# A change to a kernel

A Trainium2 kernel in raw Bass. Each change is traced through the code before it is run; then its result is given, and at the end why.

## The inputs

From the reference program:

~~~python
D_MODEL = 2048
BATCH = 1
SEQ = 512
DEPTH = 1
SB_HEADS = 8
SB_HEAD_DIM = 128
SB_WIDTH = SB_HEADS * SB_HEAD_DIM
SB_BLOCK = 128
HG_HEADS = 8
HG_KEY_DIM = 128
HG_VAL_DIM = 128
HG_K_WIDTH = HG_HEADS * HG_KEY_DIM
HG_V_WIDTH = HG_HEADS * HG_VAL_DIM
HG_CHUNK = 64
IN_COLS = 3 * SB_WIDTH + 2 * HG_K_WIDTH + 2 * HG_V_WIDTH + 2 * D_MODEL
D_FF = 5632
CONV_WIDTH = 3
EPS = 1e-6
kernel_name = "hybrid_stickbreaking_hgrn2_convffn"
_drawn_inputs = setup_inputs
def setup_inputs(seed: int = 0) -> dict:
    key = jax.random.key(seed)
    ks = jax.random.split(key, 16)
    f32 = jnp.float32
    nrm = lambda k, shape, s: jax.random.normal(k, shape, f32) * s
    return {
        "x": nrm(ks[0], (BATCH, SEQ, D_MODEL), 1.0),
        "g_mix": 1.0 + nrm(ks[1], (DEPTH, D_MODEL), 0.02),
        "w_in": nrm(ks[2], (DEPTH, D_MODEL, IN_COLS), D_MODEL ** -0.5),
        "g_q": 1.0 + nrm(ks[3], (DEPTH, SB_HEAD_DIM), 0.02),
        "g_k": 1.0 + nrm(ks[4], (DEPTH, SB_HEAD_DIM), 0.02),
        "lb_logits": nrm(ks[5], (DEPTH + 1, HG_K_WIDTH), 0.5),
        "g_hg_out": 1.0 + nrm(ks[6], (DEPTH, HG_VAL_DIM), 0.02),
        "p_a": nrm(ks[7], (DEPTH, SB_WIDTH, D_MODEL), SB_WIDTH ** -0.5),
        "p_b": nrm(ks[8], (DEPTH, HG_V_WIDTH, D_MODEL), HG_V_WIDTH ** -0.5),
        "w_o": nrm(ks[9], (DEPTH, D_MODEL, D_MODEL), D_MODEL ** -0.5),
        "g_ffn": 1.0 + nrm(ks[10], (DEPTH, D_MODEL), 0.02),
        "w_up": nrm(ks[11], (DEPTH, D_MODEL, 2 * D_FF), D_MODEL ** -0.5),
        "conv_w": nrm(ks[12], (DEPTH, CONV_WIDTH, 2 * D_FF), CONV_WIDTH ** -0.5),
        "conv_b": nrm(ks[13], (DEPTH, 2 * D_FF), 0.02),
        "w_down": nrm(ks[14], (DEPTH, D_FF, D_MODEL), D_FF ** -0.5),
    }
def setup_inputs(seed=0):
    import zlib
    import numpy as np
    out = dict(_drawn_inputs(seed))
    spreads = {}
    factors = {'g_mix': 4.102,
     'g_q': 28.393,
     'g_k': 26.674,
     'lb_logits': 2.908,
     'g_hg_out': 8.0,
     'g_ffn': 13.263,
     'conv_b': 13.085}
    for name, (base, spread) in spreads.items():
        noise = np.random.default_rng([zlib.crc32(name.encode()), seed]).standard_normal(out[name].shape)
        drawn = base * np.exp(spread * noise) if base else spread * noise
        out[name] = __import__('jax').numpy.asarray(drawn.astype(out[name].dtype))
    for name, factor in factors.items():
        out[name] = (out[name] * factor).astype(out[name].dtype)
    return out
~~~

## The kernel

This version passes the check below. Parts that the changes do not touch are left out, as marked.

~~~python
import numpy as np
import concourse.bass as bass
from concourse import mybir
F32 = mybir.dt.float32
F32R = mybir.dt.float32r
I32 = mybir.dt.int32
ALU = mybir.AluOpType
ACT = mybir.ActivationFunctionType
P = 128
SEQ = 512
DM = 2048
KT = DM // P
HEADS = 8
# ... lines 14 to 18 left out
UK = 8
UC = UK * P
WSLOTS = 4
# ... lines 22 to 26 left out
HEAD_UNITS = 14
HEAD_TILES = 7
HEADS_PER_BODY = 2
BODY1 = HEADS_PER_BODY * HEAD_UNITS
UNITS1 = HEADS * HEAD_UNITS
UNITS2 = 2 * KT
# ... lines 33 to 39 stand in the diff
START_P = START_G + 2 * GATE_TILES
START2 = START_P + PAIR_SLOTS
RAWS, PLACES = 3, 3
FOURTH = 11
START3 = START2 + UNITS2
START4 = START3 + UNITS3
HALF = SEQ // 2
KP = KT // 2
CYCLE = KP + GROUP
RING = 6
SC = 4 * P
WC = 7 * P
# ... lines 52 to 54 left out
XS = [(0, 1), (1, 2), (2, 3), (3, 4)] + [(k, k + 2) for k in range(4, KT, 2)]
WARM, HALVED = 14, 3
ROUNDED = 2
def feed_forward_slots():
# ... lines 59 to 74 left out
                ("down", [(c + 1, d - 1, GROUPS_F[10], False, True)])]
    slots += pair(8)
    slots += [("down", [whole(c, 11), whole(c + 1, 11)]) for c in range(0, 8, 2)]
# ... lines 78 to 84 stand in the diff
assert [t[1] for t in TABLE[:NPRE]] == [f for f in range(3) for _ in range(KP)] and NPRE % RING == 0
assert SLOTS == 528
DOWNS = sorted((d, c) for t in TABLE if t[0] == "down" for c, d, _, _, last in t[1] if last)
# ... lines 88 to 97 left out
WIDE_PAIRS = GATE_PAIRS
# ... lines 99 to 101 left out
TILES_G = HEADS * HEAD_TILES
# ... lines 103 to 105 left out
P_MIX, P_FFN, P_CONV = 0, KT, 2 * KT
P_LB0 = P_CONV + 2 * FT * 4
P_LB1 = P_LB0 + HEADS
P_GQ = P_LB1 + HEADS
P_GK, P_GH = P_GQ + 1, P_GQ + 2
# ... lines 111 to 117 stand in the diff
    return sum(raw_place(i) == raw_place(j) for i in range(j + 1))
class Steps:
    def __init__(self, eng, sem):
# ... lines 121 to 124 left out
    def wait(self, back=0):
        self.eng.wait_ge(self.sem, self.base + (self.n - back))
def build_program(nc, x_t, wstream, wgates, wslots, wfirst, params, out_t):
    gates_dram = nc.dram_tensor("gates_scratch", (KT, 2, P, SEQ), F32, kind="Internal").ap()
    sums_dram = nc.dram_tensor("sums_scratch", (NGATE + NPRE, P, WC), F32, kind="Internal").ap()
    base = (nc.sbuf_base + 63) // 64 * 64
    T = SEQ * 4
# ... lines 132 to 136 left out
    g_raw = [sb(f"g_raw{j}", WC, 4 * WC * j) for j in range(RAWS)]
# ... lines 138 to 142 left out
    R3 = R2 + KT * T
    R4 = R3 + KT * T
    u_both = sb("u_both", 2 * KT * SEQ, R1, F32R)
    u_hi, u_lo = u_both[:, 0:KT * SEQ], u_both[:, KT * SEQ:2 * KT * SEQ]
# ... lines 147 to 156 left out
    SP = NZ + 3 * P
# ... lines 158 to 169 left out
    kn_hi, kn_lo = (sb(n, 2 * P, 32 * 1024 + 2 * T + j * 8 * P, F32R) for j, n in enumerate(("kn_hi", "kn_lo")))
    assert 2 * T + 16 * P <= 8 * NP
    S = sb("S", NB * SEQ, at)
    cq = sb("cq", 6 * P, at + NB * T)
    kc = sb("kc", SEQ, at + NB * T + 4 * 6 * P)
    pre = sb("pre", SEQ, at + NB * T + 4 * 6 * P + T)
    suf = sb("suf", SEQ, at + NB * T + 4 * 6 * P + 2 * T)
    assert at + NB * T + 4 * 6 * P + 3 * T <= R4
    tile = [R4 + j * T for j in range(12)]
# ... lines 179 to 181 left out
    TOP = ROW[2]
    S_hi, S_lo = sb("S_hi", TOP, 40 * 1024, F32R), sb("S_lo", TOP, 40 * 1024 + 4 * TOP, F32R)
    v_hi2, v_lo2 = sb("v_hi2", 2 * P, 40 * 1024 + 8 * TOP, F32R), sb("v_lo2", 2 * P, tile[3], F32R)
# ... lines 185 to 191 stand in the diff
    g_parts = sb("g_parts", 2 * KT * SEQ, R1)
    g_out = [sb(f"g_out{j}", SEQ, tile[10 + j]) for j in range(2)]
    g_in = [sb(f"g_in{j}", 2 * SEQ, tile[2 * j]) for j in range(2)]
    xr = [sb(f"xr{j}", SEQ, tile[j]) for j in range(2)]
    hb = [sb(f"hb{j}", SEQ, tile[10 + j]) for j in range(2)]
    c0 = R4 + 12 * T
# ... lines 198 to 241 left out
    par = sb("par", NPAR, c0)
    c0 = (c0 + 4 * NPAR + 31) // 32 * 32
    lb = sb("lb", 4 * HEADS, c0)
    c0 += 16 * HEADS
# ... lines 246 to 250 left out
    ntri, nones, nmask = (sb(n, P, tile[j]) for j, n in enumerate(("ntri", "nones", "nmask")))
    banks = nc.alloc_psum_tensor("bank", [P, 8 * SEQ], F32)
    bank = [banks[:, j * SEQ:(j + 1) * SEQ] for j in range(8)]
    Z = bank[2:6]
    misc_a, misc_b = bank[6], bank[7]
    BANKS2, BANKS3 = [6, 7, 4, 5], [6, 7]
    sem = nc.alloc_semaphore
    w_in_slot = [sem(f"w_in_slot{j}") for j in range(WSLOTS)]
    g_raw_in = [sem(f"g_raw_in{j}") for j in range(RAWS + 1)]
    w_hi_ready, w_ready = sem("w_hi_ready"), sem("w_ready")
    unit_done = sem("unit_done")
    tile_out = sem("tile_out")
    par_mix_in, par_in = sem("par_mix_in"), sem("par_in")
    x_arrived = [sem(f"x_arrived{j}") for j in range(len(XS))]
# ... lines 265 to 271 left out
    sq_hi_ready, sq_ready, ssq_done, ms_ready, rs_ready = (
        sem("sq_hi_ready"), sem("sq_ready"), sem("ssq_done"), sem("ms_ready"), sem("rs_ready"))
# ... lines 274 to 278 left out
    mix_done, sig_ready, silu_done = sem("mix_done"), sem("sig_ready"), sem("silu_done")
    S_hi_ready, S_lo_ready, v_lo_ready = sem("S_hi_ready"), sem("S_lo_ready"), sem("v_lo_ready")
    xl_ready, lev_done, sel_ready, cross_ready = (
        sem("xl_ready"), sem("lev_done"), sem("sel_ready"), sem("cross_ready"))
    yb_ready, diagonal_taken = sem("yb_ready"), sem("diagonal_taken")
    prod_ready, prod_hi_ready, prod_lo_ready = sem("prod_ready"), sem("prod_hi_ready"), sem("prod_lo_ready")
    u_raw_ready, t_hi_ready, t_kp_ready = sem("u_raw_ready"), sem("t_hi_ready"), sem("t_kp_ready")
    gw_step, gw_sums, gate_step = sem("gw_step"), sem("gw_sums"), sem("gate_step")
# ... lines 287 to 299 left out
    p1_ready, up_out, first_out, a_ready, dve4_step = (
        sem("p1_ready"), sem("up_out"), sem("first_out"), sem("a_ready"), sem("dve4_step"))
# ... lines 302 to 313 left out
    def col(t, j):
        return t[:, bass.ds(j, 1)] if not isinstance(j, int) else t[:, j:j + 1]
# ... lines 316 to 342 left out
    def own_blocks(t):
        a = t[:, 4 * P:4 * P + 1]
        first = bass.AP(tensor=a.tensor, offset=a.offset, ap=[list(a.ap[0]), [3 * P, 2], [1, 2 * P]])
# ... lines 346 to 361 left out
        _, at_, width = KINDS[t - 1]
# ... lines 363 to 378 left out
    def gate_unit(k):
        return WSLOTS + START_P + KP * (k + 1)
# ... lines 381 to 394 left out
    with nc.Block() as block:
        @block.sync
        def _(sp_):
            def load_unit(n, slot):
                sp_.dma_start(w_raw[slot][:, :], wstream[n, :, :]
                              if isinstance(n, int) else wstream[bass.ds(n, 1), :, :]
                              .rearrange("o p c -> (o p) c")).then_inc(w_in_slot[slot], 16)
# ... lines 402 to 405 left out
            HC = UC // 2
            def load_half(n, half):
                here = slice(half * HC, (half + 1) * HC)
                sp_.dma_start(w_raw[n][:, here], wstream[n, :, here]).then_inc((half_in, w_in_slot)[half][n], 16)
            sp_.dma_start(par[:, 0:KT], params[:, 0:KT]).then_inc(par_mix_in, 16)
            load_half(0, 0)
            for e, (k0, k1) in enumerate(XS):
                sp_.dma_start(x_in[:, k0 * SEQ:k1 * SEQ], x_t[:, k0 * SEQ:k1 * SEQ]).then_inc(x_arrived[e], 16)
# ... lines 414 to 423 left out
            sp_.dma_start(par[:, KT:NPAR], params[:, KT:NPAR]).then_inc(par_in, 16)
            load_unit(3, 3)
            with sp_.Fori(1, START_P // WSLOTS) as r:
                for slot in range(WSLOTS):
                    sp_.wait_ge(unit_done, r * WSLOTS + (slot + 1))
                    load_unit(r * WSLOTS + slot, slot)
            for lane in range(LANES):
                sp_.wait_ge(sums_step[3][lane], 16 * (NGATE // LANES))
            for j in range(PAIR_SLOTS):
                raw = raw_place(j)
                if j == FOURTH:
                    sp_.wait_ge(t_kp_ready, KP)
                elif j < RAWS:
                    sp_.wait_ge(unit_done, WSLOTS + START_P - (3, 3, 2)[j])
# ... lines 438 to 447 stand in the diff
                else:
                    sp_.wait_ge(w_ready, START2)
                    sp_.wait_ge(unit_done, START2 + slot + 1)
                load_unit(START_P + slot, slot)
            with sp_.Fori(START2 // WSLOTS + 1, START4 // WSLOTS) as r:
                for slot in range(WSLOTS):
                    sp_.wait_ge(unit_done, r * WSLOTS + (slot + 1))
                    load_unit(r * WSLOTS + (slot - PAIR_SLOTS), slot)
            for lane in range(LANES):
                sp_.wait_ge(sums_step[3][lane], 16 * ((NGATE + NPRE) // LANES))
            for n in range(NPRE):
                if n < RING:
                    sp_.wait_ge(unit_done, WSLOTS + START4 - WSLOTS + min(n, WSLOTS - 1) + 1)
                else:
                    sp_.wait_ge(slot_done, n - RING + 1)
                sp_.dma_start(w4_raw[n % RING][:, :], sums_dram[NGATE + n, :, :]).then_inc(w4_in[n % RING], 16)
            with sp_.Fori(NPRE // RING, SLOTS // RING) as r:
                for ring in range(RING):
                    sp_.wait_ge(slot_done, r * RING + (ring + 1 - RING))
# ... lines 467 to 469 left out
            for e in range(d + 1 - STAGES, d + 1):
                _, done, value = stage_of(e)
                sp_.wait_ge(done, value)
            sp_.wait_ge(slot_done, SLOTS - RING)
            sp_.dma_start(part_sum[:, :], out_t[:, c * SEQ:]).then_inc(part_sum_in, 16)
            sp_.wait_ge(last_ready, 1)
            sp_.dma_start(out_t[:, c * SEQ:(c + 1) * SEQ], last_out[:, 0:SEQ]).then_inc(last_stored, 16)
            for half in range(2):
                at_ = SEQ + HALF * half
                sp_.wait_ge(last_ready, 2 + half)
                sp_.dma_start(out_t[:, c * SEQ + at_:c * SEQ + at_ + HALF],
                              last_out[:, at_:at_ + HALF]).then_inc(last_stored, 16)
            sp_.wait_ge(last_stored, 16 * 3)
        @block.gpsimd
        def _(pool):
# ... lines 485 to 511 left out
            def first_sums(stage_, batch):
                if stage_ > 0:
                    for lane in range(LANES):
                        pool.wait_ge(sums_step[stage_ - 1][lane], 16 * (BATCH // LANES) * (batch + 1))
                for n in range(batch * BATCH, (batch + 1) * BATCH):
# ... lines 517 to 519 left out
                    def at_(j, k=1):
                        return sums_dram[n, :, j * P:(j + k) * P]
                    if stage_ == 0:
                        pool.dma_start(sums_dram[n, :, :], wfirst[n, :, :]).then_inc(done, 16)
                    if stage_ == 1:
                        pool.dma_start(at_(S1, 2), at_(A22, 2), accum_op=ALU.add).then_inc(done, 16)
                    if stage_ == 2:
                        pool.dma_start(at_(S2), at_(S1), accum_op=ALU.add).then_inc(done, 16)
                    if stage_ == 3:
# ... lines 529 to 536 stand in the diff
            def load_gates(c, j):
                src = gates_dram[c, :, :, :] if isinstance(c, int) else \
                    gates_dram[bass.ds(c, 1), :, :, :].rearrange("o a p c -> (o a) p c")
                pool.dma_start(g_in[j][:, :].rearrange("p (a c) -> p a c", a=2),
                               src.rearrange("a p c -> p a c")).then_inc(gate_in[j], 16)
            for g in range(GATES):
                if g == GATES - 2:
                    for j in range(2):
                        pool.wait_ge(gate_stored[j], 16 * 2)
                    pool.wait_ge(unit_done, gate_unit(GATE_PAIRS - 1) - 1)
# ... lines 547 to 556 left out
            for j in range(2):
                pool.wait_ge(m_raw_ready, KT)
                pool.dma_start(xr[j][:, :], x_t[:, j * SEQ:(j + 1) * SEQ]).then_inc(xr_in[j], 16)
            with pool.Fori(0, KT // 2 - 1) as r:
                for j in range(2):
                    pool.wait_ge(tile_out, r * 2 + (2 + TILES3 + j + 1))
                    pool.dma_start(cols(out_t, r * 2 + j), hb[j][:, :]).then_inc(h_stored[j], 16)
                    pool.dma_start(xr[j][:, :], cols(x_t, r * 2 + (j + 2))).then_inc(xr_in[j], 16)
# ... lines 565 to 585 left out
        def _(act):
            steps = Steps(act, act_step)
            def split_hi(n, slot, arrived):
                act.wait_ge(w_in_slot[slot], arrived)
                act.wait_ge(unit_done, n + 1)
                act.activation(w_hi[slot][:, :], w_raw[slot][:, :], ACT.Copy).then_inc(w_hi_ready, 1)
# ... lines 592 to 604 left out
            HC = UC // 2
            def first_hi(n, half):
                here = slice(half * HC, (half + 1) * HC)
                act.wait_ge((half_in, w_in_slot)[half][n], 16)
                act.activation(w_hi[n][:, here], w_raw[n][:, here],
                               ACT.Copy).then_inc((half_hi, w_hi_ready)[half], 1)
# ... lines 611 to 615 left out
            for k in range(KT):
                for e, (k0, _) in enumerate(XS):
                    if k == k0:
                        act.wait_ge(x_arrived[e], 16)
                act.activation(cols(u_hi, k), cols(x_in, k), ACT.Copy,
                               scale=col(par, P_MIX + k)).then_inc(u_hi_ready, 1)
# ... lines 622 to 639 left out
            act.activation(lb[:, 0:2 * HEADS], lb[:, 2 * HEADS:4 * HEADS], ACT.Exp).then_inc(lb_exp, 1)
# ... lines 641 to 643 left out
            def inv_sqrt_start(ready, value, done):
# ... lines 645 to 647 left out
                act.activation(rs[:, :], rs[:, :], ACT.Exp, scale=-0.5).then_inc(done, 1)
            def squares_of(x):
                steps.did(act.activation(sq[:, :], x, ACT.Square))
                steps.wait()
                act.activation(sq_hi[:, :], sq[:, :], ACT.Copy).then_inc(sq_hi_ready, 1)
            def head_steps(i, hh, p):
# ... lines 654 to 662 left out
                def values(k):
                    act.wait_ge(vt_done, per(2, k))
                    act.activation(v_tok[:, :], misc_b[:, :], ACT.Copy)
                    act.activation(v_hi2[:, :], misc_b[:, 0:2 * P], ACT.Copy).then_inc(vt_ready, 1)
# ... lines 667 to 678 left out
                if p == (8 if late else 4):
                    inv_sqrt_start(ms_ready, nth("k"), rs_ready)
                    if per(1, 0) >= ROUNDED:
                        act.wait_ge(qk_ready, per(2, 1))
                        act.activation(qn_hi[:, :], qn[:, :], ACT.Copy).then_inc(prod_hi_ready, 1)
                if late and p == 9:
                    values(1)
                if p == 6 + 3 * late:
                    if per(1, 0) >= ROUNDED:
                        act.wait_ge(qk_ready, per(2, 2))
                        act.activation(kn_hi[:, :], kn[:, 0:2 * P], ACT.Copy).then_inc(prod_hi_ready, 1)
# ... lines 690 to 697 left out
                if p == 7 + 3 * late:
                    act.wait_ge(sp_ready, per(1, 1))
                    act.wait_ge(later_ready, per(1, 1))
                    act.activation(sp_hi[:, :], sp[:, :], ACT.Copy).then_inc(sp_hi_ready, 1)
# ... lines 702 to 714 left out
                if p == 12 + late:
                    act.wait_ge(mix_done, per(2, 1))
                    act.activation(cols(y_raw, per(1, 0)), misc_a[:, :], ACT.Copy).then_inc(act_step, 1)
                    steps.n += 1
                if p == 12 + late:
                    values(2)
                    act.wait_ge(prod_ready, per(2, 2))
                    act.activation(prod_hi[:, :], prod[:, :], ACT.Copy).then_inc(prod_hi_ready, 1)
# ... lines 723 to 726 left out
                if p == 16 + late:
# ... lines 728 to 730 left out
                    act.activation(S[:, 2 * SEQ + 3 * P:3 * SEQ], Z[3][:, 2 * P:3 * P],
                                   ACT.Copy).then_inc(cross_ready, 1)
                if p == 18 + late:
# ... lines 734 to 737 left out
                    ins.then_inc(S_hi_ready, 1)
                if p == 19 + late:
                    act.wait_ge(mix_done, per(2, 2))
# ... lines 741 to 745 left out
            def phase1_body(i):
                for hh in range(HEADS_PER_BODY):
                    for p in range(HEAD_UNITS):
                        early = i == 0 and hh == 1
                        if not (early and p in (3, 5)):
                            split_ahead(0, i, BODY1, hh * HEAD_UNITS + p)
                        if early and p in (2, 4):
                            split_ahead(0, i, BODY1, hh * HEAD_UNITS + p + 1)
                        if not i == hh == 0:
                            head_steps(i, hh - 1, HEAD_UNITS + p)
                        head_steps(i, hh, p)
# ... lines 757 to 766 stand in the diff
                act.wait_ge(gate_step, GATE_STEPS * k)
                for c, b in enumerate(gate_banks(k)):
                    if c < 6:
                        act.wait_ge(early_done, 6 * k + c + 1)
                    else:
# ... lines 772 to 777 stand in the diff
            YC = GROUP * SEQ
            def y_high(c):
                if c == 0:
# ... lines 781 to 787 stand in the diff
                if u + LEAD < 2 * GATE_TILES:
                    split_ahead(START_G, 0, 0, u)
                if u == 2 * GATE_TILES - 1:
                    gate_hi(0)
# ... lines 792 to 799 stand in the diff
                if j + 2 < PAIR_SLOTS:
                    gate_hi(j + 2)
                else:
                    if j + 2 == PAIR_SLOTS:
                        act.wait_ge(w_ready, START2)
# ... lines 805 to 812 stand in the diff
            with act.Fori(0, KT // 2) as i:
                for c in range(2):
                    for p in range(2):
                        split_ahead(START2, i, 2 * 2, 2 * c + p)
# ... lines 817 to 819 left out
                        if p == 1:
                            act.wait_ge(m_raw_ready, i * 2 + (c + 1))
                            act.activation(cols(m_hi, i * 2 + c), cols(m_raw, i * 2 + c),
                                           ACT.Copy).then_inc(m_hi_ready, 1)
            def tile3(c):
# ... lines 825 to 829 left out
                act.activation(v_raw[i % 3][:, at_:at_ + SEQ], hb[c % 2][:, :], ACT.Copy,
                               scale=col(par, P_FFN + c)).then_inc(v_raw_ready, 1)
                act.activation(sq[:, :], hb[c % 2][:, :], ACT.Square).then_inc(h_sq_ready, 1)
            def hi_kp(i):
                act.wait_ge(t_ready, KP + i + 1)
                act.activation(v_hi[i][:, 0:3 * HALF], v_raw[i % 3][:, 0:3 * HALF], ACT.Copy)
                act.activation(v_hi[i][:, 3 * HALF:VC], t_raw[:, :], ACT.Copy).then_inc(v_hi_ready, 1)
            def hi_slot(n):
                if exists(n):
# ... lines 839 to 844 left out
                    act.activation(w4_hi[ring][:, 0:width], w4_raw[ring][:, 0:width], ACT.Copy).then_inc(w4_hi_ready, 1)
# ... lines 846 to 854 left out
            act.wait_ge(unit_done, WSLOTS + START4 - 2)
# ... lines 856 to 861 left out
            def p1_copy(n, f):
# ... lines 863 to 869 left out
                act.activation(g_sum[:, 0:HALF], bank[b0][:, 0:HALF], ACT.Copy).then_inc(p1_ready, 1)
            def low_halves(f, late):
                if late:
                    act.wait_ge(slot_done, START_F[f] + KP)
                    act.wait_ge(s_raw_ready, f)
                    act.activation(part_list(late_sum, 4), bank_halves(EARLY, 7, 1),
                                   ACT.Copy).then_inc(low_copied, 1)
                else:
                    act.wait_ge(early_done, 6 * WIDE_PAIRS + f - WIDE + 1)
                    act.wait_ge(up_out, f - 1)
                    act.activation(part_list(early_sum, EARLY), bank_halves(0, EARLY, 1),
                                   ACT.Copy).then_inc(low_copied, 1)
            def n_since(n, f):
                return n - (START_F[f] + KP)
            def conv_term(n, f, which):
# ... lines 885 to 889 left out
                act.activation((y_gate, y_val)[which][:, :], a_pad[which][:, PAD:PAD + SEQ], ACT.Identity,
                               scale=col(par, at_ + 2), bias=col(par, at_ + 3)).then_inc(conv_start, 1)
# ... lines 892 to 894 left out
            def s_high(n, f):
                act.wait_ge(s_raw_ready, (f + 1))
                act.activation(s_hi[f % 8][:, :], s_raw[f % 8][:, :], ACT.Copy).then_inc(s_hi_ready, 1)
            def take_down(n, d, slots_done):
# ... lines 899 to 903 left out
                act.activation(stage_of(d)[0][:, :], down_bank(d)[:, :], ACT.Copy).then_inc(down_out, 1)
            act.sem_inc(down_out, GROUP)
            def position(n):
# ... lines 907 to 919 left out
                if at_ == 1:
                    act.wait_ge(sumsq_ready, 2)
                    act.activation(h_sq_hi[:, :], og[:, :], ACT.Copy).then_inc(x_sq_ready, 1)
                if at_ == 2:
                    act.wait_ge(unit_done, WSLOTS + START4)
# ... lines 925 to 989 left out
        def _(dve):
# ... lines 991 to 1005 left out
            HC = UC // 2
            def first_lo(n, half):
                here = slice(half * HC, (half + 1) * HC)
# ... lines 1009 to 1033 left out
            for j, at_ in enumerate((P_LB0, P_LB1)):
                dve.tensor_tensor(lb[:, (2 + j) * HEADS:(3 + j) * HEADS], par[:, at_:at_ + HEADS],
                                  lb[:, 0:HEADS], ALU.subtract).then_inc(lb_max, 1)
# ... lines 1037 to 1155 left out
            def head_steps(i, hh, p, taken=False):
                def per(a, b):
                    return i * (HEADS_PER_BODY * a) + (hh * a + b)
                def take(t, out):
                    dve.wait_ge(unit_done, per(HEAD_UNITS, WSLOTS + (4 if late and t < 2 else 2 * t + 2)))
# ... lines 1161 to 1203 left out
                if p in SUMSQ[late]:
# ... lines 1205 to 1208 left out
                    dve.wait_ge(ssq_done, nth(k))
# ... lines 1210 to 1216 left out
                if p == (8 if late else 5):
                    normed("k", kn[:, :], col(par, P_GK)).then_inc(qk_ready, 1)
# ... lines 1219 to 1292 left out
                if p == 15 and not late:
                    dve.wait_ge(mix_done, per(2, 1))
# ... lines 1295 to 1309 left out
                if p == 23:
# ... lines 1311 to 1314 left out
                    dve.tensor_tensor(yb, yb, og[:, :], ALU.mult).then_inc(yb_ready, 1)
            def take_first(i, hh):
                t = hh * HEAD_TILES
                steps.wait()
                dve.wait_ge(unit_done, i * BODY1 + hh * HEAD_UNITS + WSLOTS + 2)
                dve.tensor_tensor(qn[:, :], bank[t % 2][:, :], r_tok[:, :], ALU.mult).then_inc(tile_out, 1)
                dve.wait_ge(mix_done, 1)
# ... lines 1322 to 1327 left out
            def phase1_body(i):
                for hh in range(HEADS_PER_BODY):
                    for p in range(HEAD_UNITS):
# ... lines 1331 to 1335 left out
                        if select_first:
                            head_steps(i, hh - 1, HEAD_UNITS + p)
                            gate_product(i, hh - 1)
                        split_ahead(0, i, BODY1, hh * HEAD_UNITS + p)
                        if second:
                            low_first()
                        if not i == hh == 0 and not select_first:
                            head_steps(i, hh - 1, HEAD_UNITS + p)
                        head_steps(i, hh, p, taken=second)
            for i in range(HEADS // HEADS_PER_BODY):
                phase1_body(i)
            def gate_tile(t):
                j = t % 2
                if t > 1:
# ... lines 1350 to 1363 stand in the diff
                dve.wait_ge(t_kp_ready, kp)
                dve.tensor_tensor(part(t_raw, 0), part(u, 1), part(u, 0), ALU.subtract).then_inc(t_step, 1)
                dve.tensor_tensor(part(t_raw, 1), part(u, 3), part(u, 1), ALU.subtract)
                dve.wait_ge(t_step, 2 * kp + 1)
                dve.tensor_tensor(part(t_raw, 2), part(u, 3), part(t_raw, 0), ALU.subtract).then_inc(t_step, 1)
                dve.wait_ge(t_step, 2 * kp + 2)
                dve.tensor_tensor(part(t_raw, 3), part(u, 2), part(t_raw, 2), ALU.subtract).then_inc(t_ready, 1)
            def low_sums(kp):
                dve.wait_ge(t_hi_ready, kp + 1)
# ... lines 1373 to 1379 stand in the diff
                                  blocks(w, A22, 2).rearrange("p (a c) -> p a c", a=2),
                                  ALU.add).then_inc(gw_step, 1)
                dve.wait_ge(gw_step, u * 2 + 1)
                dve.tensor_tensor(blocks(w, S2), blocks(w, S1), blocks(w, A11), ALU.add).then_inc(gw_step, 1)
                dve.wait_ge(gw_step, u * 2 + 2)
                dve.tensor_tensor(blocks(w, S4), blocks(w, A12), blocks(w, S2), ALU.add).then_inc(gw_sums, 1)
            def gate_lo(j):
                dve.wait_ge(w_hi_ready, START_P + j + 1)
                dve.tensor_tensor(g_lo[j % PLACES][:, :], g_raw[raw_place(j)][:, :],
                                  g_hi[j % PLACES][:, :].bitcast(F32), ALU.subtract).then_inc(w_ready, 1)
            def wide_early(k):
                dve.wait_ge(p1_ready, gate_copies(k) + EARLY)
                dve.tensor_tensor(gate_high(0, EARLY), gate_high(0, EARLY), gate_low(0, EARLY),
                                  ALU.add).then_inc(gate_step, 1)
            def wide_late(k):
                dve.wait_ge(p1_ready, gate_copies(k) + 7)
# ... lines 1396 to 1422 left out
            def y_low(c):
                dve.wait_ge(y_hi_ready, c + 1)
# ... lines 1425 to 1447 stand in the diff
                k, q = j // KP - 1, j % KP
                first = j + 3 < PAIR_SLOTS and (q == KP - 2 or (k >= 0 and q == 0))
                if k >= 0 and q == 0:
                    wide_early(k)
                if first:
                    gate_sums(j + 3)
                if k >= 0 and q == 0:
                    wide_late(k)
                if j == PAIR_SLOTS - 2:
                    y_low(1)
                if j == PAIR_SLOTS - 1:
                    y_low(2)
                    y_low(3)
                if j + 2 < PAIR_SLOTS:
                    gate_lo(j + 2)
                else:
# ... lines 1464 to 1480 stand in the diff
                for c in range(2):
                    for p in range(2):
                        first = isinstance(i, int) and c == 0
                        if not (first and p == 1):
                            split_ahead(START2, i, 2 * 2, 2 * c + p)
                        if first and p == 0:
                            wide_early(GATE_PAIRS - 1)
                            wide_late(GATE_PAIRS - 1)
                            split_ahead(START2, i, 2 * 2, 1)
                            wide_step(GATE_PAIRS - 1)
                            for q in range(1, 4):
                                wide_pair(GATE_PAIRS - 1, q)
# ... lines 1493 to 1495 left out
                        dve.wait_ge(unit_done, i * 4 + (WSLOTS + START2 + 2 * c + p + 1))
# ... lines 1497 to 1512 left out
            def tile3(c):
# ... lines 1514 to 1518 left out
                dve.wait_ge(unit_done, WSLOTS + done)
                dve.tensor_tensor(hb[j][:, :], bank[BANKS3[j]][:, :], xr[j][:, :], ALU.add).then_inc(tile_out, 1)
# ... lines 1521 to 1618 left out
            def combine(n, f):
# ... lines 1620 to 1625 left out
                dve.wait_ge(p1_ready, gate_copies(GATE_PAIRS) + fn + 1)
# ... lines 1627 to 1787 left out
        def _(pe):
# ... lines 1789 to 1805 left out
            def first_products(n, kk0, kk1):
                b, k0, first, last = n % 2, UK * (n // 2), n < 2, n >= 2
# ... lines 1808 to 1818 left out
                if kk1 == UK:
                    ins.then_inc(unit_done, 1)
# ... lines 1821 to 1833 left out
            def mix(out):
# ... lines 1835 to 1846 left out
                ins.then_inc(mix_done, 1)
# ... lines 1848 to 1860 left out
            def head_steps(i, hh, p):
# ... lines 1862 to 1868 left out
                if p in SUMSQ[late] and not (late and p < HEAD_UNITS):
# ... lines 1870 to 1872 left out
                    sum_split_squares().then_inc(ssq_done, 1)
# ... lines 1874 to 1943 left out
            def first_squares(which):
                pe.wait_ge(sq_ready, which + 1)
                sum_split_squares().then_inc(ssq_done, 1)
# ... lines 1947 to 1985 left out
            def gate_highs(j, i0, i1):
                k, kp = divmod(j, KP)
                for i in range(i0, i1):
                    w, x = WIDE_PRODUCTS[i]
                    if kp == 0 and k == 0 and i == 6:
                        pe.wait_ge(tile_out, 2 + TILES_G + GATE_TILES - 1)
                    if kp == 0 and k == 1 and i == 0:
                        pe.wait_ge(tile_out, 2 + TILES_G + GATE_TILES)
                    if kp == 0 and k > 0:
                        pe.wait_ge(p1_ready, gate_copies(k - 1) + i)
# ... lines 1996 to 2008 left out
            def gate_wide(j):
                k, kp = divmod(j, KP)
                n = START_P + j
                if j == 0:
                    pe.wait_ge(ms_ready, 3 * HEADS)
# ... lines 2014 to 2037 left out
            def first_y_unit(p):
                out = bank[BANKS2[p]][:, :]
                block = lambda t, kk: t[p][:, kk * P:(kk + 1) * P]
                pe.wait_ge(w_hi_ready, START2 + p + 1)
# ... lines 2042 to 2049 left out
                pe.wait_ge(w_ready, START2 + p + 1)
                for kk in range(UK):
                    ins = nc.tensor.matmul(out, block(w_lo, kk), cols(y_hi, UK * p + kk), start=False, stop=kk == UK - 1)
                ins.then_inc(unit_done, 1)
            for j in range(PAIR_SLOTS):
                gate_wide(j).then_inc(unit_done, 1)
            last_copies = gate_copies(GATE_PAIRS - 1)
            pe.wait_ge(p1_ready, last_copies)
            for p in range(2):
                if p == 1:
                    pe.wait_ge(p1_ready, last_copies + 1)
                first_y_unit(p)
            for p in range(2, 4):
                pe.wait_ge(p1_ready, last_copies + 4 + p)
                unit(START2 + p, p, BANKS2[p], y_hi, y_lo, UK * (p % 2), True, True, y_ready, GROUP)
            with pe.Fori(1, KT // 2) as i:
                for p in range(4):
                    pe.wait_ge(tile_out, i * 4 + (TILES2 + p - 1))
                    unit(i * 4 + (START2 + p), p, BANKS2[p], y_hi, y_lo, UK * (p % 2), True, True)
            def unit3(i, p, c, half):
# ... lines 2070 to 2072 left out
                unit(i * 4 + (START3 + p), p, BANKS3[c], m_hi, m_lo, UK * half, half == 0, half == 1)
# ... lines 2074 to 2150 left out
            def in_halves(ring, at_, fs, first):
                for half in range(2):
                    here = slice(HALF * half, HALF * (half + 1))
# ... lines 2154 to 2224 left out
    return np.concatenate([a21, a12, a22, a11], axis=-1).reshape(PAIR_SLOTS, P, SC)
# ... lines 2226 to 2231 left out
    for n, slot in enumerate(TABLE):
# ... lines 2233 to 2237 left out
def whole_slots(slots):
    a21, a12, a22, a11 = (slots[:, :, j * P:(j + 1) * P] for j in range(4))
    return np.concatenate([a12, a12, a22, a11, a21, a21, a11], axis=2)
def channels(a):
    return a.reshape(-1, P).T
def kernel(x, g_mix, w_in, g_q, g_k, lb_logits, g_hg_out, p_a, p_b, w_o, g_ffn, w_up, conv_w, conv_b, w_down):
    import concourse.bacc as bacc
    from concourse.bass_utils import run_bass_kernel_spmd
    f = lambda a: np.asarray(a)
    x, g_mix, w_in, g_q, g_k, lb_logits, g_hg_out, p_a, p_b, w_o, g_ffn, w_up, conv_w, conv_b, w_down = map(
        f, (x, g_mix, w_in, g_q, g_k, lb_logits, g_hg_out, p_a, p_b, w_o, g_ffn, w_up, conv_w, conv_b, w_down))
    taps = np.stack([channels(a) for a in (conv_w[0, 0], conv_w[0, 1], conv_w[0, 2], conv_b[0])], axis=2)
    params = np.concatenate([channels(g_mix[0]), channels(g_ffn[0]), taps.reshape(P, -1),
                             channels(lb_logits[0]), channels(lb_logits[1]),
                             channels(g_q[0]), channels(g_k[0]), channels(g_hg_out[0])], axis=1)
    wslots = slot_stream(w_up[0], w_down[0])
    gates = gate_slots(w_in[0])
# ... lines 2255 to 2263 stand in the diff
    args = [nc.dram_tensor(n, a.shape, F32, kind="ExternalInput").ap() for n, a in arrays.items()]
    out = nc.dram_tensor("out_t", (P, KT * SEQ), F32, kind="ExternalOutput").ap()
    build_program(nc, *args, out)
    got = run_bass_kernel_spmd(nc, [arrays], core_ids=[0]).results[0]["out_t"]
    return got.reshape(P, KT, SEQ).transpose(2, 1, 0).reshape(1, SEQ, DM)
~~~

## The check

Each version is built for the chip and then run in the instruction-level simulator with its race detector on. The run must end, and the outputs must be finite and agree with the reference within bounds. A version can fail by a data race, a semaphore race, a deadlock, NaN or inf, wrong values, a read of memory that it has not written, or a refusal by the build. The simulator fills memory that was never written with NaN and refuses most reads of bytes that still belong to an earlier tile. The race detector takes semaphore waits and drains, with what follows from them, as order. Queue order serves between TensorE's matmuls and transposes, except in the row-tile case below; on another engine it does not order a compute instruction's write after an earlier compute instruction's read, whatever the distance. It also counts as data races, when nothing orders them, two engines on one PSUM bank and 32-partition quadrant, reads included; two matmuls from different row tiles of one tiling mode into one bank and quadrant; and two Pool instructions in which different Q7 cores both read or both write the same 16 partitions, the cores being counted from each operand's start partition. A wait on an engine's compute instruction covers its earlier compute instructions. Most reads of SBUF or PSUM bytes last written under another tensor's name are refused, padding included.

## Change 1, to the kernel above

~~~diff
--- before.py
+++ after.py
@@ -33,7 +33,7 @@
 UNITS3 = 2 * KT
 GROUP = 4
 GATES = 2 * KT
-GATE_TILES = 8
+GATE_TILES = 6
 GATE_PAIRS = (GATES - GATE_TILES) // 2
 PAIR_SLOTS = GATE_PAIRS * (KT // 2)
 START_G = UNITS1
@@ -78,7 +78,9 @@
     return slots + pair(10) + pair(12) + pair(14)
 TABLE = feed_forward_slots()
 SLOTS = len(TABLE)
-NPRE, NGATE, BATCH = 24, PAIR_SLOTS // 2, 12
+SUMMED = sorted([*range(0, PAIR_SLOTS, 2), 1, 3])
+UNSUMMED = [j for j in range(PAIR_SLOTS) if j not in SUMMED]
+NPRE, NGATE, BATCH = 24, len(SUMMED), 6
 LANES = 3
 UPS = [sum(t[0] == "up" for t in TABLE[NPRE:n]) for n in range(SLOTS + 1)]
 START_F = [TABLE.index(("up", f, 0)) for f in range(FT)]
@@ -111,7 +113,8 @@
 NPAR = P_GQ + 3
 EXP_LN_SET, SIGMOID_SET = 6, 2
 SUMSQ = [{2: "q", 4: "k", 21: "out"}, {6: "q", 7: "k", 21: "out"}]
-T_UNITS = [5, 6, 8, 10, 11, 12, 14]
+X_LOADS = {4: (0, 1, 2), 5: (3, 4, 5), 7: (6,), 10: (7,)}
+T_FIRST = 4
 def raw_place(j):
     return j % RAWS if j < FOURTH else (3, 2, 0, 1)[(j - FOURTH) % 4]
 def raw_loads(j):
@@ -185,7 +188,7 @@
     assert 8 * TOP + 8 * P <= 8 * 1024
     sq_lo = sb("sq_lo", SEQ, tile[4], F32R)
     sq_hi = sb("sq_hi", SEQ, 32 * 1024 + 8 * NP, F32R)
-    t_at = [R3 + j * 4 * T for j in range(4)] + [32 * 1024, 40 * 1024, tile[0], tile[4]]
+    t_at = [R3 + j * 4 * T for j in (0, 1, 3, 2)] + [40 * 1024, tile[0], 32 * 1024, tile[4]]
     t_both = [sb(f"t_both{j}", 4 * SEQ, a, F32R) for j, a in enumerate(t_at)]
     t_hi, t_lo = [t[:, 0:2 * SEQ] for t in t_both], [t[:, 2 * SEQ:4 * SEQ] for t in t_both]
     u_raw = [sb(f"u_raw{j}", 2 * SEQ, a) for j, a in enumerate(t_at)]
@@ -438,10 +441,10 @@
                 else:
                     before = j - RAWS - (j > FOURTH)
                     sp_.wait_ge(w_ready, START_P + before + 1)
-                if j % 2 == 0:
-                    sp_.dma_start(g_raw[raw][:, :], sums_dram[j // 2, :, :]).then_inc(g_raw_in[raw], 16)
+                if j in SUMMED:
+                    sp_.dma_start(g_raw[raw][:, :], sums_dram[SUMMED.index(j), :, :]).then_inc(g_raw_in[raw], 16)
                 else:
-                    sp_.dma_start(g_raw[raw][:, 0:SC], wgates[j // 2, :, :]).then_inc(g_raw_in[raw], 16)
+                    sp_.dma_start(g_raw[raw][:, 0:SC], wgates[UNSUMMED.index(j), :, :]).then_inc(g_raw_in[raw], 16)
             for slot in range(WSLOTS):
                 if slot == 0:
                     sp_.wait_ge(w_ready, START2 - 1)
@@ -529,8 +532,8 @@
                         pool.dma_start(at_(S4), at_(S2), accum_op=ALU.add).then_inc(done, 16)
             batches = (NGATE + NPRE) // BATCH
             for turn in range(batches + 3):
-                if turn < HEADS:
-                    pool.wait_ge(unit_done, WSLOTS + turn * HEAD_UNITS + 10)
+                if turn < 2 * HEADS:
+                    pool.wait_ge(unit_done, WSLOTS + turn // 2 * HEAD_UNITS + (3, 10)[turn % 2])
                 for stage_ in range(3, -1, -1):
                     if 0 <= turn - stage_ < batches:
                         first_sums(stage_, turn - stage_)
@@ -757,10 +760,10 @@
             for i in range(HEADS // HEADS_PER_BODY):
                 phase1_body(i)
             def gate_hi(j):
-                if j % 2 == 0:
+                if j in SUMMED:
                     act.wait_ge(g_raw_in[raw_place(j)], 16 * raw_loads(j))
                 else:
-                    act.wait_ge(gw_sums, j // 2 + 1)
+                    act.wait_ge(gw_sums, UNSUMMED.index(j) + 1)
                 act.wait_ge(unit_done, WSLOTS + START_P + ((-1, 0, 0)[j] if j < PLACES else j - PLACES + 1))
                 act.activation(g_hi[j % PLACES][:, :], g_raw[raw_place(j)][:, :], ACT.Copy).then_inc(w_hi_ready, 1)
             def gate_copy(k):
@@ -772,6 +775,23 @@
                         act.wait_ge(unit_done, gate_unit(k))
                     act.activation(g_parts.rearrange("p (a x) -> p a x", a=2)[:, :, 2 * c * SEQ + HALF:2 * c * SEQ + SEQ],
                                    bank[b].rearrange("p (a c) -> p a c", a=2), ACT.Copy).then_inc(p1_ready, 1)
+            def load_x(kp):
+                if kp == 0:
+                    act.wait_ge(S_hi_ready, HEADS)
+                if kp == 3:
+                    act.wait_ge(mix_done, 2 * HEADS)
+                if kp == 6:
+                    act.wait_ge(ssq_done, 3 * HEADS)
+                if kp == 7:
+                    act.wait_ge(yb_ready, HEADS)
+                at_ = 2 * kp * SEQ
+                act.dma_start(u_raw[kp][:, :], x_t[:, at_:at_ + 2 * SEQ]).then_inc(x_arrived[kp], 16)
+            def u_again(kp):
+                act.wait_ge(x_arrived[kp], 32)
+                for h in range(2):
+                    here = u_raw[kp][:, h * SEQ:(h + 1) * SEQ]
+                    ins = act.activation(here, here, ACT.Copy, scale=col(par, P_MIX + 2 * kp + h))
+                ins.then_inc(u_raw_ready, 1)
             def high_sums(kp):
                 act.wait_ge(t_ready, kp + 1)
                 act.activation(t_hi[kp][:, :], t_raw[:, :], ACT.Copy).then_inc(t_hi_ready, 1)
@@ -781,7 +801,7 @@
                     steps.wait()
                 if c == 2:
                     act.wait_ge(yb_ready, HEADS)
-                act.wait_ge(unit_done, gate_unit(GATE_PAIRS - 2) + c + 1)
+                act.wait_ge(unit_done, gate_unit(GATE_PAIRS - 2) + (1, 2, 4, 4)[c])
                 act.activation(y_hi[:, c * YC:(c + 1) * YC], y_raw[:, c * YC:(c + 1) * YC],
                                ACT.Copy).then_inc(y_hi_ready, 1)
             for u in range(2 * GATE_TILES):
@@ -792,8 +812,22 @@
                 if u == 0:
                     load_tables(EXP_LN_SET)
                 head_steps(HEADS // HEADS_PER_BODY, -1, HEAD_UNITS + u)
-                if u in T_UNITS:
-                    high_sums(T_UNITS.index(u))
+                k = u - T_FIRST
+                for kp in X_LOADS.get(u, ()):
+                    load_x(kp)
+                if k == 0:
+                    u_again(0)
+                    u_again(1)
+                    high_sums(0)
+                    u_again(2)
+                if 0 <= k < 6:
+                    high_sums(k + 1)
+                if 0 < k < 5:
+                    u_again(k + 2)
+                if k == 6:
+                    u_again(7)
+                if k == 7:
+                    high_sums(7)
             for j in range(PAIR_SLOTS):
                 if j == 0:
                     gate_hi(1)
@@ -805,8 +839,6 @@
                     split_ahead(START_P, 0, 0, j)
                 if j % KP == KP - 1 and j // KP < WIDE_PAIRS:
                     gate_copy(j // KP)
-                if j == 3:
-                    high_sums(KP - 1)
                 if j - (PAIR_SLOTS - KP) in Y_SLOTS:
                     y_high(Y_SLOTS.index(j - (PAIR_SLOTS - KP)))
             load_tables(SIGMOID_SET)
@@ -1350,14 +1382,6 @@
                     dve.wait_ge(gate_stored[j], 16 * (t // 2))
                 dve.wait_ge(unit_done, WSLOTS + START_G + 2 * t + 2)
                 dve.tensor_tensor(g_out[j][:, :], bank[t % 2][:, :], r_tok[:, :], ALU.mult).then_inc(tile_out, 1)
-            def u_whole(kp):
-                if kp == 0:
-                    dve.wait_ge(mix_done, 2 * HEADS)
-                if kp == 2:
-                    dve.wait_ge(ssq_done, 3 * HEADS)
-                at_ = 2 * kp * SEQ
-                dve.tensor_tensor(u_raw[kp][:, :], u_hi[:, at_:at_ + 2 * SEQ].bitcast(F32),
-                                  u_lo[:, at_:at_ + 2 * SEQ].bitcast(F32), ALU.add).then_inc(u_raw_ready, 1)
             def u_sums(kp):
                 u = u_raw[kp]
                 dve.wait_ge(u_raw_ready, kp + 1)
@@ -1373,7 +1397,7 @@
                 dve.tensor_tensor(t_lo[kp][:, :], t_raw[:, :], t_hi[kp][:, :].bitcast(F32),
                                   ALU.subtract).then_inc(t_kp_ready, 1)
             def gate_sums(j):
-                w, u = g_raw[raw_place(j)], j // 2
+                w, u = g_raw[raw_place(j)], UNSUMMED.index(j)
                 dve.wait_ge(g_raw_in[raw_place(j)], 16 * raw_loads(j))
                 dve.tensor_tensor(blocks(w, S1, 2).rearrange("p (a c) -> p a c", a=2),
                                   blocks(w, 0).unsqueeze(1).broadcast_to((P, 2, P)),
@@ -1425,23 +1449,22 @@
                 dve.tensor_tensor(y_lo[:, c * YC:(c + 1) * YC], y_raw[:, c * YC:(c + 1) * YC],
                                   y_hi[:, c * YC:(c + 1) * YC].bitcast(F32), ALU.subtract).then_inc(y_ready, 1)
             for u in range(2 * GATE_TILES):
-                if u in T_UNITS:
-                    kp = T_UNITS.index(u)
-                    u_whole(kp)
-                    if kp > 0:
-                        low_sums(kp - 1)
-                    u_sums(kp)
-                if u == T_UNITS[-1] + 1:
-                    low_sums(KP - 2)
                 if u + LEAD < 2 * GATE_TILES:
                     split_ahead(START_G, 0, 0, u)
-                if u == 2 * GATE_TILES - 2:
-                    gate_sums(1)
                 if u == 2 * GATE_TILES - 1:
                     gate_lo(0)
                 head_steps(HEADS // HEADS_PER_BODY, -1, HEAD_UNITS + u)
                 if u > 0 and u % 2 == 0:
                     gate_tile(u // 2 - 1)
+                k = u - T_FIRST
+                if k == 0:
+                    u_sums(0)
+                if 0 <= k < 7:
+                    low_sums(k)
+                if 0 <= k < 6:
+                    u_sums(k + 1)
+                if k == 7:
+                    u_sums(7)
             for j in range(PAIR_SLOTS):
                 if j == 0:
                     gate_lo(1)
@@ -1464,17 +1487,13 @@
                     split_lo(START_P + j + 2, (j + 2) % WSLOTS)
                 if k >= 0 and q == 0:
                     wide_step(k)
-                if j + 3 < PAIR_SLOTS and j % 2 == 0 and not first:
+                if j + 3 in UNSUMMED and not first:
                     gate_sums(j + 3)
                 if k >= 0 and 0 < q < 4:
                     wide_pair(k, q)
                 if j == 0:
+                    low_sums(KP - 1)
                     gate_tile(GATE_TILES - 1)
-                    u_whole(KP - 1)
-                if j == 2:
-                    u_sums(KP - 1)
-                if j == 4:
-                    low_sums(KP - 1)
                 if j == PAIR_SLOTS - 3:
                     y_low(0)
             def two_branches(i):
@@ -2255,9 +2274,9 @@
     arrays = {
         "x_t": np.ascontiguousarray(x[0].reshape(SEQ, KT, P).transpose(2, 1, 0).reshape(P, KT * SEQ)),
         "wstream": weight_stream(w_in[0], p_a[0], p_b[0], w_o[0]),
-        "wgates": np.ascontiguousarray(gates[1::2]),
+        "wgates": np.ascontiguousarray(gates[UNSUMMED]),
         "wslots": wslots,
-        "wfirst": whole_slots(np.concatenate([gates[::2], wslots[:NPRE]])),
+        "wfirst": whole_slots(np.concatenate([gates[SUMMED], wslots[:NPRE]])),
         "params": np.ascontiguousarray(params),
     }
     nc = bacc.Bacc("TRN2", target_bir_lowering=False, num_devices=1)
~~~

### Trace

1. Hunks in order.
 - `GATE_TILES` 8 to 6: GATE_PAIRS 12 to 13, PAIR_SLOTS 96 to 104, START_P 128 to 124, START2 224 to 228, START4 288 to 292.
 - `SUMMED`/`UNSUMMED`, NGATE 48 to 54, BATCH 12 to 6.
 - `X_LOADS`, `T_FIRST` replace `T_UNITS`.
 - `t_at` permuted: R3+8T and R3+12T swap; 40K, tile[0], 32K for kp 4, 5, 6.
 - sp: g_raw loads indexed through the two lists.
 - Pool: sixteen paced turns.
 - ACT: `gate_hi` counts; new `load_x`, `u_again`; `y_high` waits (1,2,4,4); new u schedule; `high_sums(7)` leaves j == 3.
 - DVE: `u_whole` removed; `gate_sums` index; new u and j schedules.
 - Host: `wgates`, `wfirst` use the lists.

2. Do the new counts divide? START_P/4 = 31, START2/4 = 57, START4/4 = 73, all whole. SUMMED holds 52 evens plus 1 and 3, which is 54. (54+24)/6 = 13 batches, and 54/6 = 9 with no batch straddling the border. Per lane: 54/3 = 18, 78/3 = 26, BATCH//LANES = 2. Turns number 13+3 = 16 = 2*HEADS; the last waits 4+7*14+10 = 112, well below the final unit count. These close.

3. Is every raw gate slot summed exactly once? UNSUMMED is 5, 7, ..., 103, 50 entries. On DVE, `first` fires at q == 6, or q == 0 with k >= 0, always with j+3 odd and at least 9. The other branch fires for `j + 3 in UNSUMMED and not first`: j = 2 gives 5 (index 0), j = 4 gives 7, j = 100 gives 103 (index 49). ACT's `gate_hi(5)` at j = 3 waits gw_sums 1, made at DVE j = 2. Slots 1 and 3 arrive at full WC width, so the removed `gate_sums(1)` has no reader left.

4. Does the u schedule deadlock? ACT u = 4: loads 0 to 2, `u_again(0)`, `u_again(1)`, `high_sums(0)`, `u_again(2)`, `high_sums(1)`. DVE u = 4: `u_sums(0)`, `low_sums(0)`, `u_sums(1)`. `u_sums(1)` needs u_raw_ready 2 and t_kp_ready 1, both available; t_ready 2 then frees ACT. Middle, u = 7: ACT waits ssq_done 24 before `load_x(6)`; DVE's head step precedes `low_sums(3)`, so the squares are not held back by it; `u_sums(4)` takes u_raw_ready 5 from ACT u = 6. Last: `u_again(7)` at u = 10, `u_sums(7)` and `high_sums(7)` at u = 11, `low_sums(7)` at j = 0. t_kp_ready runs 1 to 8 in order. No cycle appears.

5. Are the values and owners of u_raw right? `x_arrived[kp]` goes from 16 to 32, and ACT already passed 16 at the start. The scale is `P_MIX + 2 * kp + h`, the same product whose halves u_whole used to add. DMA writes and in-place ACT writes use the name u_raw, which u_sums reads, waiting u_raw_ready. Could the DMA into R3, R3+4T and R3+12T hit S or cq while DVE still reads? The offset `at` and those readers are left out, so this stays open. kp 3, whose place was swapped, waits mix_done 16. kp 6 waits for the sq_hi readers through ssq_done, and kp 7 waits yb_ready.

6. y_high after the swap: chunk 2 needs R3+8T, now kp 3, so unit 4 of the last pair; chunk 3 needs R3+12T, kp 2. Waits of 4 and 4 cover both.

7. What does an odd pair count do to PSUM? The gate products use seven banks per pair. PE lines: `if kp == 0 and k == 0 and i == 6:` waits all gate tiles but the last, so product 6 of pair 0 takes bank 0; `k == 1 and i == 0` waits the last tile, so it takes bank 1. For k > 0, product i waits `gate_copies(k - 1) + i`: i = 0 needs no copy of the preceding pair, i = 1 needs one. That is a ring of eight banks advanced by seven per pair: 2,3,4,5,6,7,0 for pair 0; 1 to 7 for pair 1. The body of `gate_banks` is left out, so the ring needs a test against the tail.

8. Test on the old count. Last pair k = 11: 7*11 = 77, 77 mod 8 = 5, so banks 7,0,1,2,3,4,5, with 6 spare. The tail uses `BANKS2 = [6, 7, 4, 5]`: p = 0 waits last_copies only (bank 6 spare), p = 1 waits +1 (bank 7 is the first copy), p = 2 waits +6 (bank 4 is the sixth), p = 3 waits +7 (bank 5 is the seventh). All four waits fit the ring exactly.

9. New count: k = 12, 84 mod 8 = 4, so the last pair holds 6,7,0,1,2,3,4 and the spare is bank 5. `BANKS2` and the waits are unchanged. `first_y_unit(0)` starts in bank 6 after `pe.wait_ge(p1_ready, last_copies)`, which covers pairs 0 to 11 only. Bank 6 now holds product 0 of pair 12, not yet known to be copied. p = 1 in bank 7 waits one copy and needs two.

10. Does another wait order ACT's copy of bank 6 first? p = 0 waits w_hi_ready START2+1; ACT splits that unit in iteration j = 102, while `gate_copy(12)` runs at j = 103, after that iteration's split of START2+1. So neither split covers the copy. y columns 0 to 7 are chunks 0 and 1, whose lows come at DVE j = 101 and 102. Lines 2042 to 2049 are left out, but the printed waits give no edge from the copy. If the ring were anchored at the end instead, pair 0 would start at bank 3 and reach bank 1 at i = 6, where the tile_out wait leaves out the last tile: another uncovered overlap.

11. Weighing: the counts, the sums and the u chain hold. The R3 loads are a possible fault that cannot be settled. The tail is a definite one: TensorE writes bank 6 while ScalarE's read of it is unordered. The Trainium skill's PSUM page says two engines on one bank and quadrant collide, and that hardware does not arbitrate. The forecast is a data race on PSUM at the start of phase 2, with overwritten sums as its consequence.

Verdict before the run: it fails with a data race (chance of passing: 9 in 100).

### Result

The version failed with a data race.

~~~text
RaceCondition: Single-core race (core 0)
WRITE(w_raw1_50) without proper synchronization with prior op READ(g_hi0_64) which is PE instruction #4970, but this WRITE is only synchronized with PE instructions through #4963. The current op is SDMA packets on HWDGE queue of SP (qSPDynamicHW) engines 0,1,2,3,4,5,6,7,8,9,10,11,12,13,14,15 (#244 on engine 0).
Prior Instruction I-19240 :  PE Matmult out=[dt.float32@bank_set+2048:[[4096, 128], [1, 512]]] in=[dt.float32r@u_both_70_set+6912:[[16384, 128], [8192, 2], [1, 256]], dt.float32r@g_hi0_64_set:[[896, 128], [1, 128]]] start_tensor_calc=False stop_tensor_calc=False tile_size=(128, 128) tile_position=(0, 0) 
Current Instruction I-509 :  SP DMACopy wait:S[unit_done]>=230 out=[dt.float32@w_raw1_50_set:[[1024, 128], [1, 1024]]] in=[dt.float32@wstream_set+16384000:[[1024, 128], [1, 1024]]] queue=qSPDynamicHW mode=Copy oob_is_err=True cce_op=AluOpType.bypass single_packet=False ant_dge_precooked=True  update:S[w_in_slot1]+=16
~~~

## Trying a fix

SP's load of `w_raw1` waits `unit_done` 230, that is `START2 + slot + 1` for slot 1. PE instruction #4970 still reads `g_hi0`; the wait covers PE only through #4963. With START_P = 124, 230 means gate unit j = 101 is done. Places go by j % 3: with 96 slots the last users of places 0, 1, 2 were 93, 94, 95; with 104 they are 102, 103, 101. `GATE_TILES = 6` set this off. Slot 1 must wait for 102 (231); slot 2, likely over place 1, for 103 (232). Same slip in PE's tail: the last pair, likely on banks 6,7,0,1,2,3,4 as step 9 counts, needs 1, 2 and 7 copies before banks 6, 7 and 4. Raising the waits keeps `BANKS2` and its left-out readers.

~~~diff
--- before.py
+++ after.py
@@ -451,5 +451,5 @@
                 else:
                     sp_.wait_ge(w_ready, START2)
-                    sp_.wait_ge(unit_done, START2 + slot + 1)
+                    sp_.wait_ge(unit_done, START2 + min(slot + 2, WSLOTS))
                 load_unit(START_P + slot, slot)
             with sp_.Fori(START2 // WSLOTS + 1, START4 // WSLOTS) as r:
@@ -2074,11 +2074,11 @@
                 gate_wide(j).then_inc(unit_done, 1)
             last_copies = gate_copies(GATE_PAIRS - 1)
-            pe.wait_ge(p1_ready, last_copies)
+            pe.wait_ge(p1_ready, last_copies + 1)
             for p in range(2):
                 if p == 1:
-                    pe.wait_ge(p1_ready, last_copies + 1)
+                    pe.wait_ge(p1_ready, last_copies + 2)
                 first_y_unit(p)
             for p in range(2, 4):
-                pe.wait_ge(p1_ready, last_copies + 4 + p)
+                pe.wait_ge(p1_ready, last_copies + 7)
                 unit(START2 + p, p, BANKS2[p], y_hi, y_lo, UK * (p % 2), True, True, y_ready, GROUP)
             with pe.Fori(1, KT // 2) as i:
~~~

Slots 1, 2 and 3 now wait 231, 232 and 232, so each load follows the last reader of its place. Unit 103 needs no phase 2 weight, since its halves are made at j = 101, so ACT's split at j = 103 cannot close a cycle. The PE waits stop at the seventh copy, which `gate_copy` reaches without phase 2 products. The left-out layout and arrival counts remain the risk; a pass is likely. Chance of passing: 82 in 100.

The patched version passed the check.

The pass confirms that the longer waits close the reported race and that no deadlock follows; the patched version was not run on a chip. No run tested the slot 2 change or the PE hunk alone: the first rests on a left-out layout, the second on the left-out body of `gate_banks`. The patch cures the reported fault. The first product of phase 2 now waits for one copy of the last pair, while bank 5 likely stands spare.

## Why change 1 failed

The rule, from the check: a DMA write must be ordered after TensorE's earlier reads of the same bytes. Before the change, slot 1's wait of 226 was exactly the `unit_done` value of j = 93 (4 + 128 + 94), the last user of place 0, so the wait for that unit protected the operand. `w_ready` at START2 marks the last `gate_lo`; through `gate_hi(103)` it follows only the unit of j = 100, which the wait of 230 already covers.

A chip would be exposed too: the code leaves the DMA free to overwrite operands being read, and the Trainium skill's architecture page calls unsynchronised access to the same memory a real hazard. Corruption on a chip was not run.

The trace in hindsight. The forecast of a data race held, but its place did not. Step 11 put the race "on PSUM at the start of phase 2"; the reported race is in SBUF. Step 11 also says "the counts, the sums and the u chain hold", which is true of the counts of step 2 but not of the count in SP's wait, which fell one short. No step tested that wait.

The tail fault of steps 9 and 10 was not reported. The message's bank 4 fits the ring of step 9, as the seventh product of the last pair. The patched version keeps `BANKS2` and raises the waits for banks 6, 7 and 4 to 1, 2 and 7 copies; the wait for bank 5 was 7 before and stays. Whether the tail fault alone would fail was not run.

Steps 5, 6 and 7 leaned on left-out layouts and `gate_banks`. The pass clears step 5's R3 doubt for the check only.

To carry over. When a change alters the remainder of a slot count by the length of a buffer rotation, recompute which slot last reads each buffer and compare its completion value with every wait that releases the memory to a later load.
